# A change to a kernel

A Trainium2 kernel in raw Bass. Each change is traced through the code before it is run; then its result is given, and at the end why.

## The inputs

From the reference program:

~~~python
D_MODEL = 1024
BATCH = 1
SEQ = 512
DEPTH = 2
N_EVEN = (DEPTH + 1) // 2
N_ODD = DEPTH // 2
A_HEADS = 8
HEAD_DIM = 64
A_WIDTH = A_HEADS * HEAD_DIM
ATTN_BLOCK = 128
B_WIDTH = D_MODEL // 2
B_BLOCKS = 8
B_BLOCK_DIM = B_WIDTH // B_BLOCKS
CONV_WIDTH = 4
RG_C = 8.0
IN_AB = 3 * A_WIDTH + A_HEADS + 2 * B_WIDTH
C_WIDTH = 2 * D_MODEL
C_GROUPS = 8
C_GROUP_DIM = C_WIDTH // C_GROUPS
C_CHUNK = 128
MEM_LEN = 256
X_HEADS = 4
X_HEAD_DIM = D_MODEL // X_HEADS
N_GROUPS = 4
EXPERTS_PER_GROUP = 8
N_EXPERTS = N_GROUPS * EXPERTS_PER_GROUP
TOP_K = 2
D_EXPERT = D_MODEL // 2
EPS = 1e-6
kernel_name = "hybrid_fox_rglru_gmlp_hmoe"
~~~

The reference program's inputs, by name, type and shape:

~~~text
x: float32 [1, 512, 1024]
mem: float32 [1, 256, 1024]
norm_mix: float32 [2, 1024]
norm_cross: float32 [2, 1024]
norm_mem: float32 [2, 1024]
norm_ffn: float32 [2, 1024]
ab_w_in: float32 [1, 1024, 2568]
ab_f_bias: float32 [1, 8]
ab_q_gain: float32 [1, 64]
ab_k_gain: float32 [1, 64]
ab_conv_w: float32 [1, 4, 512]
ab_conv_b: float32 [1, 512]
ab_wa: float32 [1, 8, 64, 64]
ab_ba: float32 [1, 512]
ab_wx: float32 [1, 8, 64, 64]
ab_bx: float32 [1, 512]
ab_lambda: float32 [1, 512]
ab_w_out: float32 [1, 1024, 1024]
c_w_in: float32 [1, 1024, 4096]
c_b_in: float32 [1, 4096]
c_v_gain: float32 [1, 2048]
c_w_s: float32 [1, 8, 128, 128]
c_b_s: float32 [1, 8, 128]
c_w_out: float32 [1, 2048, 1024]
x_wq: float32 [2, 1024, 1024]
x_wkv: float32 [2, 1024, 2048]
x_wo: float32 [2, 1024, 1024]
x_q_gain: float32 [2, 256]
x_k_gain: float32 [2, 256]
moe_wg: float32 [2, 1024, 4]
moe_bg: float32 [2, 4]
moe_we: float32 [2, 1024, 32]
moe_be: float32 [2, 32]
moe_w_gate: float32 [2, 32, 1024, 512]
moe_w_up: float32 [2, 32, 1024, 512]
moe_w_down: float32 [2, 32, 512, 1024]
~~~

## The kernel

This version passes the check below. Parts that the changes do not touch are left out, as marked.

~~~python
from contextlib import ExitStack
import concourse.bass as bass
from concourse import mybir
F32 = mybir.dt.float32
F32R = mybir.dt.float32r
U32 = mybir.dt.uint32
I32 = mybir.dt.int32
ACT = mybir.ActivationFunctionType
ALU = mybir.AluOpType
AX = mybir.AxisListType
P = 128
D = 1024
KD = D // P
T = 512
TM = T // P
MEM = 256
MM = MEM // P
LAYERS = 2
# ... lines 19 to 31 left out
EXPERTS = GROUPS * PER_GROUP
# ... lines 33 to 38 left out
PAIRS = EXPERTS // 2
BATCHES = PAIRS // 2
# ... lines 41 to 46 left out
LAST_MIX = ((6, 7, 5, 1), (2, 4, 3, 0))
# ... lines 48 to 59 left out
def dense_plan():
    plan, unit = {}, 0
    for layer in range(LAYERS):
# ... lines 63 to 100 left out
def round_plan():
    names, half = [], {}
    for l in range(LAYERS):
# ... lines 104 to 146 left out
NORMS = [(kind, l) for l in range(LAYERS) for kind in ("mix", "mem", "cross")]
# ... lines 148 to 151 left out
for _name, _parts, _shape in (("fbias", A_HEADS, (1,)), ("qg", A_DIM, (1,)), ("kg", A_DIM, (1,)),
                              ("convw", P, (4, CONV)), ("convb", P, (4,)), ("bab", P, (4,)), ("bxb", P, (4,)),
                              ("lam", P, (4,)), ("xqg", P, (LAYERS, 2)), ("xkg", P, (LAYERS, 2)),
                              ("gcol", P, (LAYERS, KD)), ("ub", P, (16,)), ("vg", P, (16,)),
                              ("rbias", P, (LAYERS, GROUPS + EXPERTS))):
# ... lines 157 to 161 left out
def program(nc, A, out):
    ctx = ExitStack()
    with ctx:
# ... lines 165 to 196 left out
        before = sb("before", [P, P], F32R)
# ... lines 198 to 212 left out
        gcols = sb("gcols", [P, 3 * LAYERS * KD])
# ... lines 214 to 216 left out
        grow = sb("grow", [P, LAYERS, KD])
# ... lines 218 to 243 left out
        gstage = sb("gstage", [LAYERS * KD, P], over="work", skip=7168)
        gstage2 = sb("gstage2", [2 * LAYERS * KD, P], over="work", skip=7680)
# ... lines 246 to 344 left out
        ps = ctx.enter_context(nc.psum_tensor("ps", [P, 8, 512], F32))
# ... lines 346 to 361 left out
        S = {n: sem(n) for n in (
# ... lines 363 to 369 left out
            "h_ready hT_done hT_ready yh_ready y_split mixed y_added half_down half_mixed half_out"
        ).split()}
        over_full = [sem(f"over_full{l}") for l in range(LAYERS)]
        over_step = [sem(f"over_step{l}") for l in range(LAYERS)]
# ... lines 374 to 458 left out
        def gain_of_step(t):
            for (name, l), t0 in STEP0.items():
                if t0 <= t < t0 + STEPS * PLAN[name, l][1]:
                    if name not in GAIN_OF:
                        return None
                    at_ = (KINDS.index(GAIN_OF[name]) * LAYERS + l) * KD + (t - t0) % KD
# ... lines 465 to 495 left out
            raise AssertionError(t)
        N_STEPS = _steps
        items_x = [(h, i) for h in range(X_HEADS) for i in range(TM)]
        N_ITEMS = len(items_x)
        SCORES, SCORE_BANK, PT_BANK, Q_BANK, O_BANK = 3, (2, 0, 1), (4, 7), (2, 3, 2, 3, 3, 3, 3, 3), 5
        FOX_PT = (pt0, pt1, pt2, pt3)
        FOX_UNITS = [(g, j) for g in range(A_PAIRS) for j in range(TM)]
        TOPS = [(g, tiles) for g in range(A_PAIRS) for tiles in ((3, 0), (2, 1))]
        def fox_pt(g, e, j):
            return FOX_PT[2 * (g % 2) + e][:, PT_AT[j]:PT_AT[j] + T - j * P]
        def fox_scores(u):
            return 4 + 2 * (u % 2)
        def fox_out(g):
            return 2 * (g % 2)
        @block.sync
        def _(sp):
            def free_slot(unit, l):
                user = USED_BY[unit]
                if user is not None:
                    dense, moe = units_before(user + 1)
                    if dense > units_before(user)[0]:
                        sp.wait_ge(wl_ready, STEPS * dense)
                    else:
                        sp.wait_ge(stage_used, (moe + 1) // 2)
                elif SLOT[unit] == RING:
                    sp.wait_ge(w_used, STEPS * units_before(unit)[0])
                elif SLOT[unit] == RING + 1:
                    sp.wait_ge(acc_done, PLAIN["nmem", l, MM - 1] + 1)
                    sp.wait_ge(squares, nats_upto("mem", l))
                elif SLOT[unit] == RING + 2:
                    sp.wait_ge(S["rec_ready"], 4)
                elif SLOT[unit] == RING + 3:
                    sp.wait_ge(S["pt_done"], N_ITEMS * (l + 1))
                elif SLOT[unit] == RING + 4:
                    sp.wait_ge(S["o_done"], X_HEADS * (l + 1))
                elif SLOT[unit] == ONCE + 1:
                    sp.wait_ge(S["q_turned"], KD * (l + 1))
                elif SLOT[unit] in (RING + 5, RING + 6, ONCE):
                    if SLOT[unit] == RING + 6:
                        sp.wait_ge(w_used, STEPS * units_before(unit)[0])
                    sp.wait_ge(acc_done, PLAIN["route", l, 0] + 1)
            def load_dense(name, l, u):
                free_slot(u, l)
                src, cols = dense_unit(name, l, u - PLAN[name, l][0])
                sp.dma_start(slot(u, cols), src).then_inc(ring_full[SLOT[u]], 16)
            sp.dma_start(x[:, 0, :], x_in[:, 0, :]).then_inc(x_loaded[0], 16)
            load_dense("in", 0, 0)
            for m in range(1, TM):
                sp.dma_start(x[:, m, :], x_in[:, m, :]).then_inc(x_loaded[m], 16)
            for (name, l), (u0, n) in PLAN.items():
                if name != "moe":
                    for u in range(u0 + (1 if name in ("in", "cin") else 0), u0 + n):
                        load_dense(name, l, u)
                    continue
                for q in range(PAIRS):
                    for j in range(2 * STAGES):
                        u = u0 + 2 * STAGES * q + j
                        free_slot(u, l)
                        src, cols = expert_unit(l, q, j)
                        if SLOT[u] == RING + 6:
                            n = UNIT // cols // 2
                            for part, half in enumerate(slot_halves(u, cols)):
                                sp.dma_start(half, src[:, n * part:n * (part + 1)]).then_inc(ring_full[SLOT[u]], 16)
                        else:
                            sp.dma_start(slot(u, cols), src).then_inc(ring_full[SLOT[u]], 16)
                if l + 1 < LAYERS:
                    load_dense("cin", l + 1, PLAN["cin", l + 1][0])
                sp.wait_ge(S["tab_ready"], l + 1)
                n = sp.value_load(mosti[0:1, 0:1], min_val=0, max_val=T)
                with sp.If(n > CAP):
                    with sp.Fori(1, PASSES) as c:
                        with sp.If(n > c * CAP):
                            sp.wait_ge(stage_used, STAGES * PAIRS * (l + 1))
                            with sp.Fori(0, PAIRS) as e:
                                for part, k in enumerate((0, 10, 12)):
                                    sp.wait_ge(over_step[l], c * (OVER * PAIRS) + e * OVER + (1 - OVER * PAIRS + k))
                                    for j in range(4):
                                        src, cols = expert_unit(l, e, 4 * part + j)
                                        sp.dma_start(slot(u0 + OVER_AT[j], cols), src).then_inc(over_full[l], 16)
                            sp.wait_ge(over_step[l], c * (OVER * PAIRS) + 1)
                            settle(sp)
                        sp.nop()
                sp.nop()
                if l + 1 < LAYERS:
                    sp.wait_ge(S["y_added"], TM * PAIRS * (l + 1))
            for m in range(TM):
                sp.wait_ge(S["half_out"], TM * (LAYERS - 1) + m + 1)
                sp.dma_start(x_out[:, m, 0:512], x[:, m, 0:512]).then_inc(out_stored, 16)
            sp.wait_ge(out_stored, 2 * 16 * TM)
        @block.tensor
        def _(pe):
            pe.wait_ge(consts_ready, 1)
            def begin(name):
                after(pe, taken[HALF[name]], NTH[name])
                return 4 * HALF[name]
            def dense(name, l, c, hi, lo, flip=False, rows=TM, ready=None, between={}, k0=0, lead=None):
                b = begin((name, l, c))
                steps = steps_of(name)
                t0 = first_step(name, l, c)
                def step(k, tiles):
                    for m in tiles:
                        for i, (w, a) in enumerate(((wh, hi), (wl, hi), (wh, lo))):
                            flags = dict(start=(k == 0 and i == 0), stop=(k == steps - 1 and i == 2))
                            if flip:
                                mm = pe.matmul(ps[:, b + m, 0:T], w[:, (t0 + k) % STAGE, m * P:(m + 1) * P],
                                               a[:, k, :], **flags)
                            else:
                                mm = pe.matmul(ps[:, b + m, :], a[:, (k + k0) % steps, m * P:(m + 1) * P],
                                               w[:, (t0 + k) % STAGE, :], **flags)
                    return mm
                if lead:
                    for m in range(rows):
                        for k in range(STAGE):
                            lead(m, k)
                            pe.wait_ge(wl_ready, t0 + k + 1)
                            mm = step(k, [m])
                            if m == rows - 1:
                                mm.then_inc(w_used, 1)
                for k in range(STAGE if lead else 0, steps):
                    if k in between:
                        between[k]()
                    pe.wait_ge(wl_ready, t0 + k + 1)
                    if ready:
                        ready(k)
                    mm = step(k, range(rows))
                    mm.then_inc(w_used, 1)
            def idle_products(bank, n):
                for _ in range(n):
                    pe.matmul(ps[:, bank, :].rearrange("p (a n) -> p a n", n=P), identr[:, :],
                              identr[:, :].unsqueeze(1).to_broadcast([P, TM, P]), start=True, stop=True)
            def idle_turns(bank, n):
                for _ in range(n):
                    pe.transpose(ps[:, bank, 0:P], ident[:, :], ident[:, :])
            def norm_T(kind, l, tiles):
                for m in tiles:
                    name = (kind, l, m)
                    after(pe, taken[HALF[name]], NTH[name] - (1 if kind == "ncross" or m else 0))
                    b = first_bank(name)
                    src = mem if kind == "nmem" else x
                    for k in range(KD):
                        if k == 0 and kind == "nmem":
                            pe.wait_ge(S["mem_loaded"], 16 * (l + 1))
                        if k == 0 and kind == "ncross":
                            pe.wait_ge(res_added, TM * 2 * l + m + 1)
                        if k == 0 and kind == "nmix" and l == 0:
                            pe.wait_ge(x_loaded[m], 16)
                        if k == 0 and kind == "nmix" and l and m == 0:
                            pe.wait_ge(S["half_out"], TM * (l - 1) + 2)
                        if k == (0 if m else KD // 2) and kind == "nmix" and l:
                            pe.wait_ge(S["y_added"], TM * (PAIRS * l - 1) + m + 1)
                        mm = pe.transpose(ps[:, b + k // 4, (k % 4) * P:(k % 4 + 1) * P],
                                          src[:, m, k * P:(k + 1) * P], ident[:, :])
                    mm.then_inc(acc_done, 1)
            def norm_row(l, bank):
                pe.wait_ge(norm_rstd, nats_upto("mix", l))
                for m in range(TM):
                    mm = pe.matmul(ps[:, bank, m * P:(m + 1) * P], rnorm[:, 0, m:m + 1].to_broadcast([P, P]), ident[:, :],
                                   start=True, stop=True)
                return mm
            def tile_ready(kind, l, turns):
                def wait(m, k):
                    if (m, k) in turns:
                        norm_T(kind, l, [turns[m, k]])
                    if k == 0:
                        wait_taken(pe, (kind, l, m))
                return wait
            def thin_f(l):
                b = begin(("f", l, 0))
# ... lines 664 to 670 left out
                pe.transpose(ps[:, b + 2, 0:2 * LAYERS * KD], gstage2[:, :], ident[0:2 * LAYERS * KD, 0:2 * LAYERS * KD])
# ... lines 672 to 687 left out
            def routing(l):
# ... lines 689 to 717 left out
                if l + 1 < LAYERS:
# ... lines 719 to 723 left out
                idle_products(b + 2, 5 if l + 1 < LAYERS else 19)
# ... lines 725 to 835 left out
            def gmlp(l):
                pe.wait_ge(S["y_added"], TM * PAIRS * l)
# ... lines 838 to 1007 left out
            def experts(l):
                u0 = PLAN["moe", l][0]
                q0, b0 = PAIRS * l, BATCHES * l
                for side in range(2):
                    half_taken(pe, ("total", l, 0), side)
                def unit(q, stage, p):
                    return u0 + 2 * STAGES * q + 2 * stage + p
                def loaded(q, stage):
                    for p in range(2):
                        u = unit(q, stage, p)
                        pe.wait_ge(ring_full[SLOT[u]], full(u))
                    return lambda p: weights(unit(q, stage, p), 512 if stage < 4 else 1024)
                def do_gather(b, block, bank):
                    if block == 0:
                        pe.wait_ge(S["oh_ready"], b0 + b + 1)
                    if bank == GATHER:
                        after(pe, S["xg_ready"], 4 * (b0 + b) + block)
                        if b == 1 and block == 0:
                            pe.wait_ge(S["rows_ready"], 2 * (l + 1))
                    gather(b, bank, block).then_inc(S["x_gathered"], 1)
                def first_gathers():
                    pe.wait_ge(S["xn_hi"], 2 * TM * (l + 1))
                    def add_half(a, low, m, block):
                        bank = FIRST_BANKS[block]
                        for kk in range(2):
                            k = 2 * block + kk
                            mm = pe.matmul(ps[:, bank, kk * 256:(kk + 1) * 256], a[:, m, k * P:(k + 1) * P],
                                           oh[:, 0, m, :], start=(m == 0 and not low and kk == 0),
                                           stop=(m == TM - 1 and low and kk == 1))
                        return mm
                    for m in range(TM):
                        if m < TM - 1:
                            pe.wait_ge(S["oh_tile"], (TM - 1) * l + m + 1)
                        else:
                            pe.wait_ge(S["oh_ready"], b0 + 1)
                        for block in range(4):
                            add_half(xnh, False, m, block)
                    pe.wait_ge(S["xn_low"], 2 * (l + 1))
                    for blocks in ((0, 1), (2, 3)):
                        for m in range(TM):
                            pe.wait_ge(S["xn_lo"], 6 * l + 3 + m)
                            for block in blocks:
                                mm = add_half(xnl, True, m, block)
                                if m == TM - 1:
                                    mm.then_inc(S["x_gathered"], 1)
                def turn_rows():
                    pe.wait_ge(S["rows_src"], l + 1)
                    for bank, src in ((ROW_BANKS[0], table_src), (ROW_BANKS[1], scale_src)):
                        for m in range(TM):
                            mm = pe.transpose(ps[:, bank, m * P:(m + 1) * P], src[:, m, :], ident[:, :])
                        mm.then_inc(S["rows_turned"], 1)
                def do_mix(q, m, bank):
                    if m == 0:
                        pe.wait_ge(S["selT_ready"], q0 + q + 1)
                        after(pe, S["y_added"], 4 * (q0 + q))
                        for half in range(2):
                            pe.wait_ge(S["y_split"], 2 * (q0 + q) + half + 1)
                            mm = mix_half(q, 0, bank, half)
                    else:
                        if m >= 2 and bank != GATE:
                            pe.wait_ge(S["y_added"], 4 * (q0 + q) + 4 - m)
                        mm = mix(q, m, bank)
                    mm.then_inc(S["mixed"], 1)
                def do_hidden(q, bank, part):
                    if bank == GATE:
                        pe.wait_ge(S["xg_ready"], 4 * (b0 + q // 2) + 2 * part + 2)
                        if part == 0:
                            after(pe, S["silu_done"], q0 + q)
                    elif part == 0:
                        after(pe, S["h_ready"], q0 + q)
                    w = loaded(q, 2 * bank + part)
                    hidden_in(bank, q // 2, q % 2, part, w).then_inc(stage_used, 1)
                def do_down(q, part):
                    if part == 0:
                        pe.wait_ge(S["hT_ready"], q0 + q + 1)
                        after(pe, S["y_added"], 4 * (q0 + q) - 1)
                    down(part, loaded(q, 4 + part)).then_inc(stage_used, 1)
                def last_down(q):
                    pe.wait_ge(S["hT_ready"], q0 + q + 1)
                    after(pe, S["y_added"], 4 * (q0 + q) - 1)
                    down(0, loaded(q, 4)).then_inc(stage_used, 1)
                    w = loaded(q, 5)
                    down_half(0, w).then_inc(S["half_down"], 1)
                    down_half(1, w).then_inc(stage_used, 1)
                def last_mix(q):
                    pe.wait_ge(S["selT_ready"], q0 + q + 1)
                    pe.wait_ge(S["y_added"], 4 * (q0 + q))
                    for half in range(2):
                        pe.wait_ge(S["y_split"], 2 * (q0 + q) + half + 1)
                        for m in range(TM):
                            for i, a in enumerate((yh, yl)):
                                mm = pe.matmul(ps[:, LAST_MIX[half][m], :], selT[:, q % 2, m * P:(m + 1) * P],
                                               a[:, 512 * half:512 * (half + 1)], start=(i == 0), stop=(i == 1))
                            mm.then_inc(S["mixed" if half else "half_mixed"], 1)
                def pair(q):
                    b = q // 2
                    more = b + 1 < BATCHES
                    if more or q == 2 * b:
                        do_hidden(q, GATE, 0)
                    if q == 0:
                        all_taken(pe, ("nmix", l + 1, 0))
                        turn_rows()
                    do_hidden(q, GATE, 1)
                    do_hidden(q, UP, 0)
                    do_hidden(q, UP, 1)
                    if more:
                        do_gather(b + 1, 2 * (q % 2), GATHER)
                    if q:
                        do_mix(q - 1, 2, Y)
                    pe.wait_ge(S["h_ready"], q0 + q + 1)
                    after(pe, S["hT_ready"], q0 + q)
                    hidden_T().then_inc(S["hT_done"], 1)
                    if q:
                        do_mix(q - 1, 3, MIX)
                    if q + 1 == PAIRS:
                        last_down(q)
                        last_mix(q)
                        return
                    do_down(q, 0)
                    do_down(q, 1)
                    if more:
                        do_gather(b + 1, 2 * (q % 2) + 1, GATHER)
                    else:
                        do_hidden(q + 1, GATE, 0)
                    do_mix(q, 0, MIX)
                    do_mix(q, 1, Y)
                if l + 1 < LAYERS:
                    pe.wait_ge(S["wsT_ready"], 2)
                first_gathers()
                for q in range(PAIRS - 1):
                    pair(q)
                pe.wait_ge(S["tab_ready"], l + 1)
                n = pe.value_load(mosti[0:1, 0:1], min_val=0, max_val=T)
                pair(PAIRS - 1)
                with pe.If(n > CAP):
                    pe.wait_ge(S["y_added"], TM * PAIRS * (l + 1))
                    with pe.Fori(1, PASSES) as c:
                        with pe.If(n > c * CAP):
                            with pe.Fori(0, PAIRS) as e:
                                at_ = lambda k: c * (OVER * PAIRS) + e * OVER + (1 - OVER * PAIRS + k)
                                def fetched(part):
                                    pe.wait_ge(over_full[l], c * (192 * PAIRS) + e * 192 + (64 * (part + 1) - 192 * PAIRS))
                                pe.wait_ge(over_step[l], at_(3))
                                for k in range(KD):
                                    for m in range(TM):
                                        for i, a in enumerate((xnh, xnl)):
                                            mm = pe.matmul(ps[:, MIX + k // 4, k % 4 * P:(k % 4 + 1) * P],
                                                           a[:, m, k * P:(k + 1) * P], oh[:, 0, m, 0:P],
                                                           start=(m == 0 and i == 0), stop=(m == TM - 1 and i == 1))
                                mm.then_inc(over_step[l], 1)
                                pe.wait_ge(over_step[l], at_(5))
                                slot_weights(0, 0, lambda m: tew[:, 0:2, m, :])
                                slots_T(0, 0).then_inc(over_step[l], 1)
                                pe.wait_ge(over_step[l], at_(9))
                                fetched(0)
                                hidden_in(GATE, 0, 0, 0, lambda p: weights(u0 + OVER_AT[p], 512))
                                hidden_in(GATE, 0, 0, 1, lambda p: weights(u0 + OVER_AT[2 + p], 512)).then_inc(over_step[l], 1)
                                pe.wait_ge(over_step[l], at_(11))
                                fetched(1)
                                hidden_in(UP, 0, 0, 0, lambda p: weights(u0 + OVER_AT[p], 512))
                                hidden_in(UP, 0, 0, 1, lambda p: weights(u0 + OVER_AT[2 + p], 512)).then_inc(over_step[l], 1)
                                pe.wait_ge(over_step[l], at_(13))
                                hidden_T().then_inc(over_step[l], 1)
                                pe.wait_ge(over_step[l], at_(15))
                                fetched(2)
                                down(0, lambda p: weights(u0 + OVER_AT[p], 1024))
                                down(1, lambda p: weights(u0 + OVER_AT[2 + p], 1024)).then_inc(over_step[l], 1)
                                for m in range(TM):
                                    pe.wait_ge(over_step[l], at_(18 + 2 * m))
                                    mix(0, m, MIX).then_inc(over_step[l], 1)
                            pe.wait_ge(over_step[l], c * (OVER * PAIRS) + 1)
                            settle(pe)
                        pe.nop()
                pe.nop()
            for l in range(LAYERS):
                if l == 0:
                    idle_turns(6, 4)
                    pe.wait_ge(S["gains_loaded"], 16)
                    pe.transpose(ps[:, 7, 0:LAYERS * KD], gstage[:, :], ident[0:LAYERS * KD, 0:LAYERS * KD])\
                      .then_inc(S["gains_turned"], 1)
                    norm_T("nmix", l, [0])
                    idle_turns(6, 16)
                else:
                    norm_T("nmix", l, range(2))
                    pe.wait_ge(S["half_out"], TM * l)
                    idle_turns(LAST_MIX[0][3], 4)
                fox(l) if l % 2 == 0 else gmlp(l)
                cross(l)
                routing(l)
                experts(l)
        @block.scalar
        def _(act):
            pos = [0]
            links = [0]
            def link(ins):
                links[0] += 1
                ins.then_inc(achain, 1)
                act.wait_ge(achain, links[0])
            def split(key, c, between=None):
                first = first_step(*key, c)
                for s in sorted(between or {}):
                    pos[0] = split_hi(act, pos[0], first + s)
                    between[s]()
                pos[0] = split_hi(act, pos[0], first + steps_of(key[0]))
            def split_next(n=STAGE):
                pos[0] = split_hi(act, pos[0], min(pos[0] + n, N_STEPS))
            nsq = [0]
            def tile_square(kind, src, m, throwaway):
                after(act, squares, nsq[0])
                nsq[0] += 1
                i = KINDS.index(kind)
                act.activation(throwaway[:, :], src[:, m, :], ACT.Square, scale=float(D) ** -0.5,
                               accum_out=mean[:, i, m:m + 1]).then_inc(squares, 1)
            def x_square(event, m):
                act.wait_ge(res_added, TM * event + m + 1)
                tile_square("cross", x, m, junk)
            def x_square_after_experts(l, m):
                act.wait_ge(S["y_added"], TM * (PAIRS * (l + 1) - 1) + m + 1)
# ... lines 1226 to 1483 left out
            def experts(l):
                q0, b0 = PAIRS * l, BATCHES * l
                for m in range(TM):
                    xn_high(1, m)
                if l + 1 < LAYERS:
# ... lines 1489 to 1504 left out
                def pair(q):
# ... lines 1506 to 1517 left out
                    if q + 1 == PAIRS:
# ... lines 1519 to 1522 left out
                        if l + 1 < LAYERS:
# ... lines 1524 to 1532 left out
                for q in range(PAIRS - 1):
# ... lines 1534 to 1536 left out
                pair(PAIRS - 1)
                with act.If(n > CAP):
                    with act.Fori(1, PASSES) as c:
                        with act.If(n > c * CAP):
                            with act.Fori(0, PAIRS) as e:
                                at_ = lambda k: c * (OVER * PAIRS) + e * OVER + (1 - OVER * PAIRS + k)
# ... lines 1543 to 1553 left out
                            act.wait_ge(over_step[l], c * (OVER * PAIRS) + 1)
# ... lines 1555 to 1557 left out
            for i, kind in enumerate(KINDS):
                act.dma_start(gstage[:, :] if i == 0 else gstage2[LAYERS * KD * (i - 1):LAYERS * KD * i, :],
                              A["norm_" + kind].rearrange("l (k p) -> (l k) p", p=P))\
                   .then_inc(S["gains_loaded2" if i else "gains_loaded"], 16)
            for l in range(LAYERS):
# ... lines 1563 to 1572 left out
            for m in range(TM):
                act.wait_ge(S["y_added"], TM * (PAIRS * LAYERS - 1) + m + 1)
# ... lines 1575 to 1577 left out
        def _(dve):
# ... lines 1579 to 1593 left out
            def norm(kind, l):
                if l == 0:
                    dve.wait_ge(S["gains_turned"], 1)
                    dve.tensor_copy(gcols[:, 0:LAYERS * KD], ps[:, 7, 0:LAYERS * KD]).then_inc(S["gains_ready"], 1)
# ... lines 1598 to 1646 left out
            def fox(l):
# ... lines 1648 to 1661 left out
                def f_inputs():
                    b = round_done(dve, ("f", l, 0))
                    dve.tensor_copy(gcols[:, LAYERS * KD:], ps[:, b + 2, 0:2 * LAYERS * KD])
# ... lines 1665 to 2037 left out
                dve.drain()
            def row_sources():
                shape = [P, TM, 2, EXPERTS // 2]
                for side in range(2):
                    for j in range(2):
                        rows = table_src[:, :, 64 * side:64 * (side + 1)].rearrange("p m (r w e) -> p m r w e", r=2, w=2)
                        dve.tensor_copy(rows[:, :, :, j, :],
                                        tab[:, side:EXPERTS:2, :, j].rearrange("p e m -> p m e").unsqueeze(2).to_broadcast(shape))
                dve.tensor_copy(scale_src[:, :, :], xrs[:, :].unsqueeze(2).to_broadcast([P, TM, P])).then_inc(S["rows_src"], 1)
            def rows_out(l):
                for i, rows in enumerate((table_rows, scale_rows)):
                    dve.wait_ge(S["rows_turned"], 2 * l + i + 1)
                    ins = dve.tensor_copy(rows[:, :], ps[:, ROW_BANKS[i], :])
                    ins.then_inc(S["rows_ready"], 1)
                dve.wait_ge(S["rows_ready"], 2 * (l + 1))
            def most_slots(l):
                b = round_done(dve, ("total", l, 0))
                link(dve.tensor_reduce(most[:, :], ps[:, b, 0:EXPERTS], AX.X, ALU.max))
                link(dve.tensor_copy(mosti[:, :], most[:, :]))
                dve.engine_nop().then_inc(took(("total", l, 0)), 1)
                dve.engine_nop().then_inc(over_step[l], 1)
                dve.engine_nop().then_inc(S["tab_ready"], 1)
            def hidden():
                by_row = lambda v: v.rearrange("p (c k) -> p k c", k=KF)
                return dve.scalar_tensor_tensor(out=hh[:, :].rearrange("p (k c) -> p k c", k=KF), in0=by_row(ps[:, UP, :]),
                                                scalar=wcol[:, 0:1], in1=by_row(sg[:, :]), op0=ALU.mult, op1=ALU.mult)
            def weight_columns():
                return [dve.tensor_reduce(wcol[p * SLOTS:(p + 1) * SLOTS, :],
                                          ps[p * SLOTS:(p + 1) * SLOTS, UP, 4 * p:4 * p + 4].rearrange("p (a b) -> p a b", b=2),
                                          AX.X, ALU.add) for p in range(2)]
            def slots_out(q):
                return dve.tensor_copy(selT[:, q % 2, :], ps[:, SEL, :])
            def results_lo():
                return dve.tensor_tensor(yl[:, :], ps[:, Y:Y + 2, :].rearrange("p a n -> p (a n)"), yh[:, :].bitcast(F32),
                                         ALU.subtract)
            def result_lo(half):
                part = slice(512 * half, 512 * (half + 1))
                return dve.tensor_tensor(yl[:, part], ps[:, Y + half, :], yh[:, part].bitcast(F32), ALU.subtract)
            def add(m, bank):
                return dve.tensor_tensor(x[:, m, :], ps[:, bank:bank + 2, :].rearrange("p a n -> p (a n)"), x[:, m, :],
                                         ALU.add)
            def xn_lo(l, c, m):
                dve.wait_ge(S["xn_hi"], 2 * TM * l + TM * c + m + 1)
                dve.tensor_tensor(half_row(xnl[:, m, :], c), half_by_row(x[:, m, :], c), half_row(xnh[:, m, :], c).bitcast(F32),
                                  ALU.subtract).then_inc(S["xn_lo"], 1)
            def experts(l):
                q0, b0 = PAIRS * l, BATCHES * l
                def columns(b):
                    after(dve, S["x_gathered"], 4 * (b0 + b))
                    if b == 0:
                        for m in range(TM):
                            ins = dve.tensor_tensor(oh[:, 0, m, :].rearrange("p (e s) -> p e s", s=SLOTS),
                                                    iota[:, :].unsqueeze(1).to_broadcast([P, 4, SLOTS]),
                                                    tab[:, 0:4, m, 0:1].to_broadcast([P, 4, SLOTS]), ALU.is_equal)
                            ins.then_inc(S["oh_tile"] if m < TM - 1 else S["oh_ready"], 1)
                        return
                    four = [P, TM, 4, SLOTS]
                    dve.tensor_tensor(oh[:, 0, :, :].rearrange("p m (e s) -> p m e s", s=SLOTS),
                                      iota[:, :].unsqueeze(1).unsqueeze(1).to_broadcast(four),
                                      tab[:, 4 * b:4 * b + 4, :, 0:1].rearrange("p e m o -> p m e o").to_broadcast(four),
                                      ALU.is_equal).then_inc(S["oh_ready"], 1)
                def slot_rows(q):
                    after(dve, S["mixed"], 4 * (q0 + q - 1))
                    after(dve, S["h_ready"], q0 + q)
                    rows, number = selr[:, q % 2, :], slot_no[:, 0:1]
                    dve.stream_shuffle(rows, table_rows[:, :], [q] * 32)
                    link(dve.stream_shuffle(wtmp[:, :], table_rows[:, :], [EXPERTS // 2 + q] * 32))
                    link(dve.scalar_tensor_tensor(out=wtmp[:, :], in0=rows, scalar=number, in1=wtmp[:, :], op0=ALU.is_equal,
                                                  op1=ALU.mult, accum_out=wcol[:, 0:1]))
                    dve.scalar_tensor_tensor(out=wtmp[:, :], in0=rows, scalar=number, in1=scale_rows[:, :], op0=ALU.is_equal,
                                             op1=ALU.mult, accum_out=wcol[:, 1:2]).then_inc(S["wcol_ready"], 1)
                    dve.wait_ge(S["wcol_ready"], q0 + q + 1)
                    dve.tensor_scalar(selT[:, q % 2, :], rows, number, None, ALU.is_equal).then_inc(S["selT_ready"], 1)
                def do_add(q, m, bank):
                    dve.wait_ge(S["mixed"], 4 * (q0 + q) + m + 1)
                    add(m, bank).then_inc(S["y_added"], 1)
                def hide(q):
                    dve.wait_ge(stage_used, STAGES * (q0 + q) + 4)
                    dve.wait_ge(S["silu_done"], q0 + q + 1)
                    dve.wait_ge(S["wcol_ready"], q0 + q + 1)
                    after(dve, S["hT_done"], q0 + q)
                    hidden().then_inc(S["h_ready"], 1)
                def last_adds(q):
                    for half, m in ((0, 0), (0, 1), (1, 0), (0, 2), (1, 1), (0, 3), (1, 2), (1, 3)):
                        if half:
                            dve.wait_ge(S["mixed"], 4 * (q0 + q) + m + 1)
                        else:
                            dve.wait_ge(S["half_mixed"], TM * l + m + 1)
                        xs = x[:, m, 512 * half:512 * (half + 1)]
                        dve.tensor_tensor(xs, ps[:, LAST_MIX[half][m], :], xs, ALU.add)\
                           .then_inc(S["y_added" if half else "half_out"], 1)
                def pair(q):
                    if q == 0:
                        rows_out(l)
                        slot_rows(0)
                    if q % 2 == 0 and q // 2 + 1 < BATCHES:
                        columns(q // 2 + 1)
                    hide(q)
                    if q:
                        do_add(q - 1, 2, Y)
                        do_add(q - 1, 3, MIX)
                    if q + 1 < PAIRS:
                        slot_rows(q + 1)
                    for half in range(2):
                        dve.wait_ge(S["yh_ready"], 2 * (q0 + q) + half + 1)
                        result_lo(half).then_inc(S["y_split"], 1)
                    if q + 1 == PAIRS:
                        last_adds(q)
                        if l + 1 < LAYERS:
                            split_next()
                        return
                    do_add(q, 0, MIX)
                    do_add(q, 1, Y)
                columns(0)
                for m in range(TM):
                    xn_lo(l, 1, m)
                token_weights(l)
                slot_table(l)
                row_sources()
                most_slots(l)
                for q in range(PAIRS - 1):
                    pair(q)
                n = dve.value_load(mosti[0:1, 0:1], min_val=0, max_val=T)
                pair(PAIRS - 1)
                with dve.If(n > CAP):
                    split_table()
                    with dve.Fori(1, PASSES) as c:
                        with dve.If(n > c * CAP):
                            dve.tensor_scalar(iotac[:, :], iotac[:, :], float(CAP), None, ALU.add)
                            dve.drain()
                            with dve.Fori(0, PAIRS) as e:
                                at_ = lambda k: c * (OVER * PAIRS) + e * OVER + (1 - OVER * PAIRS + k)
                                dve.wait_ge(over_step[l], at_(0))
                                dve.tensor_copy(tew[:, :, :, :], tabw[:, bass.ds(e * 2, 2), :, :].bitcast(F32))
                                dve.tensor_copy(te[:, :, :, :], tab[:, bass.ds(e * 2, 2), :, :]).then_inc(over_step[l], 1)
                                dve.wait_ge(over_step[l], at_(1))
                                for p in range(2):
                                    dve.tensor_tensor(oh[:, 0, :, p * SLOTS:(p + 1) * SLOTS],
                                                      iotac[:, :].unsqueeze(1).to_broadcast([P, TM, SLOTS]),
                                                      te[:, p, :, 0:1].to_broadcast([P, TM, SLOTS]), ALU.is_equal)\
                                       .then_inc(over_step[l], 1)
                                dve.wait_ge(over_step[l], at_(6))
                                for ins in weight_columns():
                                    ins.then_inc(over_step[l], 1)
                                slots_out(0).then_inc(over_step[l], 1)
                                dve.wait_ge(over_step[l], at_(12))
                                hidden().then_inc(over_step[l], 1)
                                dve.wait_ge(over_step[l], at_(17))
                                results_lo().then_inc(over_step[l], 1)
                                for m in range(TM):
                                    dve.wait_ge(over_step[l], at_(19 + 2 * m))
                                    add(m, MIX).then_inc(over_step[l], 1)
                            dve.wait_ge(over_step[l], c * (OVER * PAIRS) + 1)
                            settle(dve)
                        dve.nop()
                dve.nop()
                dve.wait_ge(S["y_added"], TM * PAIRS * (l + 1))
            for l in range(LAYERS):
                norm("nmix", l)
                fox(l) if l % 2 == 0 else gmlp(l)
                cross(l)
                route(l)
                experts(l)
        @block.gpsimd
        def _(pool):
            links = [0]
            def link(ins):
# ... lines 2205 to 2262 left out
            for l in range(LAYERS):
# ... lines 2264 to 2301 left out
                if l + 1 < LAYERS:
# ... lines 2303 to 2316 left out
def layout(inputs):
# ... lines 2318 to 2333 left out
    for name, key in (("xqg", "x_q_gain"), ("xkg", "x_k_gain"), ("gcol", "norm_ffn")):
        put(name, np.concatenate([cols(a[key][l]) for l in range(LAYERS)], axis=1))
# ... lines 2336 to 2354 left out
~~~

## The check

Each version is built for the chip and then run in the instruction-level simulator with its race detector on. The run must end, and the outputs must be finite and agree with the reference within bounds. A version can fail by a data race, a semaphore race, a deadlock, NaN or inf, wrong values, a read of memory that it has not written, or a refusal by the build. The simulator fills memory that was never written with NaN and refuses most reads of bytes that still belong to an earlier tile.

## Change 1, to the kernel above

~~~diff
--- before.py
+++ after.py
@@ -1092,9 +1092,10 @@
                 def last_mix(q):
                     pe.wait_ge(S["selT_ready"], q0 + q + 1)
                     pe.wait_ge(S["y_added"], 4 * (q0 + q))
-                    for half in range(2):
-                        pe.wait_ge(S["y_split"], 2 * (q0 + q) + half + 1)
-                        for m in range(TM):
+                    for m in range(TM):
+                        for half in range(2):
+                            if m == 0:
+                                pe.wait_ge(S["y_split"], 2 * (q0 + q) + half + 1)
                             for i, a in enumerate((yh, yl)):
                                 mm = pe.matmul(ps[:, LAST_MIX[half][m], :], selT[:, q % 2, m * P:(m + 1) * P],
                                                a[:, 512 * half:512 * (half + 1)], start=(i == 0), stop=(i == 1))
@@ -2118,7 +2119,7 @@
                     after(dve, S["hT_done"], q0 + q)
                     hidden().then_inc(S["h_ready"], 1)
                 def last_adds(q):
-                    for half, m in ((0, 0), (0, 1), (1, 0), (0, 2), (1, 1), (0, 3), (1, 2), (1, 3)):
+                    for half, m in ((0, 0), (1, 0), (0, 1), (1, 1), (0, 2), (1, 2), (0, 3), (1, 3)):
                         if half:
                             dve.wait_ge(S["mixed"], 4 * (q0 + q) + m + 1)
                         else:
~~~

### Trace

1. The diff, hunk by hunk.
   - Hunk 1, `last_mix` on the tensor queue: the loops over `half` and `m` swap. The `y_split` wait is kept only at `m == 0`. It touches the eight banks of `LAST_MIX`, plus `half_mixed` and `mixed`.
   - Hunk 2, `last_adds` on the vector queue: the order of the eight adds changes. It touches the same banks, the halves of `x`, and `half_out` and `y_added`.

2. Hunk 1, operands. With `LAST_MIX = ((6, 7, 5, 1), (2, 4, 3, 0))`, the writes now go to banks 6, 2, 7, 4, 5, 3, 1, 0. Does any matmul read `yh` or `yl` before it is split?
   - At m=0, half=0 the queue waits for `y_split` at 2*(q0+q)+1; at m=0, half=1 it waits for 2*(q0+q)+2.
   - Trips m=1, 2 and 3 follow both waits on the same queue, so both halves are split by then. The wait before bank 7 is stricter than before.
   - The `Y` banks that `result_lo` reads are released no earlier than before. This is closed by `if m == 0: pe.wait_ge(S["y_split"], ...)`.

3. Hunk 1, counts. `mm.then_inc(S["mixed" if half else "half_mixed"], 1)` still gives four increments to each semaphore, in m order.
   - Vector add (0, m) waits for `half_mixed` at TM*l+m+1, and (1, m) waits for `mixed` at 4*(q0+q)+m+1.
   - Tensor production order (0,0),(1,0),(0,1),... equals the new consumption order.
   - `last_mix` waits for none of these adds between its matmuls, so no cycle arises.

4. Hunk 2, the data in `x`. Which readers rely on the counts?
   - The sync store of tile m waits for `half_out`; that still counts (0,0) to (0,3) in order.
   - Readers of a whole tile wait for `y_added` at m+1. Add (0,m) still precedes (1,m) on the vector queue, so both halves of tile m are covered.
   - The contents of `x` are therefore safe under the new order.

5. Hunk 2, the banks. All eight are occupied by the last mix, and layer 1 begins with `norm_T("nmix", l, range(2))`. What does each of its waits release?
   - Tile 0, k=0: `half_out` >= TM*0+2 = 2. In the old order this means (0,0),(0,1), which frees only banks 6 and 7. At k=4 it also waits for `y_added` of tile 0. The transposes write `b + k // 4`, so tile 0 must use b=6, banks 6 and 7.
   - New order: `half_out` at 2 means (0,0),(1,0),(0,1), so banks 6, 2 and 7 are free. Tile 0 is safe.

6. Tile 1. `first_bank` is left out, but its result can be bounded from the passing code. For m=1 the only waits are `after(pe, taken[HALF[name]], NTH[name] - 1)` and, at k=0, `y_added` >= TM*(PAIRS-1)+2.
   - Old order up to (1,1): (0,0),(0,1),(1,0),(0,2),(1,1), freeing 6, 7, 2, 5 and 4.
   - Two adjacent banks from that set are 4-5, 5-6 or 6-7. The `- 1` lets tile 1 run without waiting for tile 0's products to be taken, so it cannot share 6 or 7 with them. That leaves b=4: bank 4 for k=0..3 and bank 5 for k=4..7.

7. New order up to (1,1): (0,0),(1,0),(0,1),(1,1), which frees 6, 2, 7 and 4. Bank 5 is read by (0,2), now the fifth add, after the increment that tile 1 waits for.
   - Tile 1 writes bank 5 at k=4 after only four transposes into bank 4, and the line `k == (0 if m else KD // 2)` places no further wait there.
   - Does something else order it? In `experts`, `pe.wait_ge(S["y_added"], TM * PAIRS * (l + 1))` lies inside `pe.If(n > CAP)`, so it applies only on overflow. The `half_out` wait for TM*l comes after `norm_T`. The `taken` count concerns earlier rounds, not these adds.
   - So the tensor write to bank 5 and the vector read of bank 5 are unordered. The Trainium skill's PSUM page says that the chip does not arbitrate such a meeting and raises a collision error.

8. Remaining place: `idle_turns(LAST_MIX[0][3], 4)` writes bank 1 after `half_out` reaches 4, hence after (0,3). That holds in both orders.

9. Weighing. The matmul reorder, the counts and the data in `x` hold. The old add order let `y_added` of tile 1 vouch for bank 5 as well, and the new order removes that. Wrong values could follow from overwriting bank 5, but the unordered access itself is met first. Only an overflow of `CAP` in layer 0 would hide it. The forecast is a data race on bank 5 at the start of layer 1.

Verdict before the run: it fails with a data race (chance of passing: 6 in 100).

### Result

The version failed with a data race.

~~~text
PsumBankConflict: PSUM bank conflict (core 0): PE WRITE(ps) and the earlier DVE READ(ps) both use PSUM bank 5, partitions 0-31, and nothing orders them: the earlier instruction is DVE instruction #646 and engine PE is only synchronized with DVE instructions through #645.
Prior Instruction I-14106 : DVE TensorTensor wait:S[half_mixed]>=3 out=[dt.float32@x_49_set+2048:[[4096, 128], [1, 512]]] in=[dt.float32@ps_set+2560:[[4096, 128], [1, 512]], dt.float32@x_49_set+2048:[[4096, 128], [1, 512]]] op=AluOpType.add  update:S[half_out]++1
Current Instruction I-5928 :  PE Matmult out=[dt.float32@ps_set+2560:[[4096, 128], [1, 128]]] in=[dt.float32@ident_62_set:[[128, 128], [1, 128]], dt.float32@x_49_set+1536:[[4096, 128], [1, 128]]] start_tensor_calc=True stop_tensor_calc=True is_transpose=True tile_size=(128, 128) tile_position=(0, 0) 
~~~

## Trying a fix

Step 7 found this fault: bank 5 is the message's `ps_set+2560`. DVE #646 is add (0, 2), raising `half_out`; #645, add (1, 1), is the last that tile 1's `y_added` wait covers. Exchanging banks 5 and 2 in `LAST_MIX` frees 4 and 5 by then, without another wait.

~~~diff
--- before.py
+++ after.py
@@ -45,5 +45,5 @@
 ROW_BANKS = (GATHER, Y)
 WS_BANKS = (1, 3)
-LAST_MIX = ((6, 7, 5, 1), (2, 4, 3, 0))
+LAST_MIX = ((6, 7, 2, 1), (5, 4, 3, 0))
 RING = 6
 MOE_RING = 13
~~~

The first four adds now read banks 6, 5, 7 and 4, so the waits of tiles 0 and 1 cover every bank they write. Banks 5 and 2 are both written after the second `y_split` wait, so `result_lo` has finished. Bank 2 is freed later, yet `gmlp` first waits for all adds of layer 0. Bank 1 stays put. The remaining risk is a left-out use of `LAST_MIX`; a pass is very likely. Chance of passing: 92 in 100.

The patched version passed the check.

The run confirms that the exchanged banks remove the reported conflict and that no second fault shows in the simulator; the patched version was not run on a chip. It cures the fault: the adds that tile 1's wait already covers now include bank 5's reader. Both new orders stay, and only bank 2 is freed later than in change 1. A `half_out` wait at k=4 of tile 1 in `norm_T` would be another place.

## Why change 1 failed

The rule is the Trainium skill's PSUM page: accesses of two engines to one bank and quadrant must be ordered, whatever the addresses. Before the change, add (0,2) preceded (1,1) on the vector queue, so the one `y_added` count that tile 1 awaits vouched for its second bank too. On a chip the result can be wrong if the two accesses overlap; it was not run there.

The trace in hindsight. Steps 6 and 7 decided it, and both hold: tile 1 starts at bank 4, reaches bank 5 at k=4, and add (0,2) had moved behind (1,1).

Step 6 inferred `first_bank`, which is left out, from the waits of the passing code; the message bears that out for tile 1. Step 7's account of the `n > CAP` path concerns an overflow that the message does not show being taken.

The matmul reorder of steps 2 and 3 is not in the reported pair. The patched version keeps it, together with the new add order, and passes, though no run tests either hunk alone. The wrong values of step 9 would be a consequence of this race.

To carry over. When reordering PSUM reads on one queue, list for each wait on a counter that the queue raises which banks are already read under the old and the new order, and include the reads that raise another counter, as add (0,2) does here. A wait meant for one tile's data may also be releasing another add's bank.
